# A change to a kernel

A Trainium2 kernel in raw Bass. Each change is traced through the code before it is run; then its result is given, and at the end why.

## The inputs

From the reference program:

~~~python
D_MODEL = 2048
BATCH = 1
SEQ = 256
DEPTH = 1
MEM_LEN = 256
NORM_EPS = 1e-6
DA_HEADS = 8
DA_QK_DIM = 64
DA_V_DIM = 2 * DA_QK_DIM
DA_WIDTH = DA_HEADS * DA_V_DIM
Q_BLOCK = 128
HG_HEADS = 8
HG_DK = 128
HG_DV = 128
HG_WIDTH = HG_HEADS * HG_DV
HG_CHUNK = 64
MIX_WIDTH = DA_WIDTH + HG_WIDTH
DA_Q_COLS = DA_HEADS * 2 * DA_QK_DIM
DA_K_COLS = DA_HEADS * 2 * DA_QK_DIM
DA_V_COLS = DA_WIDTH
HG_KEY_COLS = HG_HEADS * HG_DK
HG_VAL_COLS = HG_HEADS * HG_DV
IN_SIZES = (DA_Q_COLS, DA_K_COLS, DA_V_COLS, HG_KEY_COLS, HG_KEY_COLS, HG_VAL_COLS, HG_VAL_COLS)
IN_COLS = sum(IN_SIZES)
IN_SPLITS = tuple(int(v) for v in np.cumsum(IN_SIZES)[:-1])
REL_BUCKETS = 32
REL_MAX_DIST = 128
CX_HEADS = 4
CX_HEAD_DIM = 128
CX_WIDTH = CX_HEADS * CX_HEAD_DIM
FFN_HIDDEN = ((8 * D_MODEL // 3 + 255) // 256) * 256
N_MIXERS = 2
N_HEADS = 16
HEAD_DIM = 128
N_KV_GROUPS = 4
HEADS_PER_GROUP = N_HEADS // N_KV_GROUPS
CMP_BLOCK = 32
CMP_STRIDE = 16
CMP_HIDDEN = 2 * HEAD_DIM
def setup_inputs(seed=0):
    out = dict(first_inputs(seed))
    for name, value in second_inputs(seed + 1).items():
        if name != "x":
            out[name + "_2"] = value
    return out
def setup_inputs(seed=0):
    import zlib
    import numpy as np
    out = dict(_drawn_inputs(seed))
    spreads = {}
    factors = {'mix_post_g': 3.448,
     'cross_pre_g': 4.381,
     'cross_post_g': 4.263,
     'mem_norm_g': 2.83,
     'ffn_pre_g': 3.685,
     'ffn_post_g': 5.279,
     'da_subln_g': 4.14,
     'hg_onorm_g': 5.927,
     'rel_bias_2': 3.511,
     'mix_norm_g_2': 8.0,
     'ffn_norm_g_2': 6.915,
     'final_norm_g_2': 7.747,
     'cmp_pos_k_2': 8.0,
     'cmp_pos_v_2': 10.162}
    for name, (base, spread) in spreads.items():
        noise = np.random.default_rng([zlib.crc32(name.encode()), seed]).standard_normal(out[name].shape)
        drawn = base * np.exp(spread * noise) if base else spread * noise
        out[name] = __import__('jax').numpy.asarray(drawn.astype(out[name].dtype))
    for name, factor in factors.items():
        out[name] = (out[name] * factor).astype(out[name].dtype)
    return out
~~~

## The kernel

This version passes the check below. Parts that the changes do not touch are left out, as marked.

~~~python
from contextlib import ExitStack
import concourse.bass as bass
from concourse import mybir
F32 = mybir.dt.float32
F32R = mybir.dt.float32r
ALU = mybir.AluOpType
ACT = mybir.ActivationFunctionType
X = mybir.AxisListType.X
P = 128
D = 2048
T = 2
S = T * P
NB = 512
HB = 256
SLOTS = 4
UE = 1024
EPS = 1e-6
DA_H, DA_D = 8, 64
HG_H, HG_D = 8, 128
Q_DA, K_DA, V_DA, F_HG, Q_HG, I_HG, G_HG = (1024 * n for n in range(7))
# ... lines 21 to 26 left out
FH = 5632
PAIRS = FH // NB
# ... lines 29 to 33 left out
NC_, CSTR, CLEN, CHID = 15, 16, 32, 256
# ... lines 35 to 64 left out
def build(nc, a, out):
    ctx = ExitStack()
    with ctx:
        base = (nc.sbuf_base + 31) // 32 * 32
        place = {}
        def at(name, shape, offset, dt=F32):
            return nc.alloc_sbuf_tensor_at(name, shape, dt, offset=base + offset)
        o_raw, o_wh, o_wl = 0, 16384, 32768
        o_ah, o_al = 49152, 65536
        o_x, o_ga, o_gb, o_r = 81920, 98304, 106496, 114688
# ... lines 75 to 78 left out
        act_hi = at("act_hi", [P, 16, S], o_ah, F32R)
        act_lo = at("act_lo", [P, 16, S], o_al, F32R)
# ... lines 81 to 85 left out
        g_b = at("g_b", [P, D], o_gb)
        b_da = at("b_da", [P, DA_H, S], o_ga)
        ff_s = at("ff_s", [P, T, NB], o_ga)
        ff_h = at("ff_h", [P, T, NB], o_ga + 4096)
        ht_hi = at("ht_hi", [P, FKT, S], o_r, F32R)
# ... lines 91 to 97 stand in the diff
        o += 8192
        masks = at("masks", [P, 1024], o); o += 4096
        dec = at("dec", [P, LEVELS, S], o)
        junk_m1 = at("junk_m1", [P, D], o)
# ... lines 102 to 133 left out
        for n in range(2):
            if n == 1:
                post = at("post", [P, 2, CLEN], o); o += 256
# ... lines 137 to 162 left out
        ident = at("ident", [P, P], o); o += 512
# ... lines 164 to 166 left out
        sub_g = at("sub_g", [P, P], o); o += 512
# ... lines 168 to 173 left out
        ss8 = st[:, 96:104].rearrange("p (t c) -> p t c", t=T)
        ss_y = st[:, 104:106]
# ... lines 176 to 180 left out
        ss16 = st[:, 32:64]
# ... lines 182 to 185 left out
        def sem(name):
            return ctx.enter_context(nc.semaphore(name))
        raw_full = [sem(f"raw_full{n}") for n in range(SLOTS)]
        hi_done, lo_done, unit_used = sem("hi_done"), sem("lo_done"), sem("unit_used")
        pair_free = [sem("pair_free0"), sem("pair_free1")]
        consts_in, masks_in, mem_in = sem("consts_in"), sem("masks_in"), sem("mem_in")
        tables_in, ident_in = sem("tables_in"), sem("ident_in")
        x_in = [sem(f"x_in{n}") for n in range(4)]
        ga_in, gb_in, bias_in = sem("ga_in"), sem("gb_in"), sem("bias_in")
        gains_in, gains_turned, gains_ready = sem("gains_in"), sem("gains_turned"), sem("gains_ready")
        chain_a, chain_d, chain_p = sem("act_step"), sem("dve_step"), sem("pool_step")
        tab_ready, bt_ready, bt_sb, bc_sb, bt_stored = (
# ... lines 198 to 210 stand in the diff
            "out2": spec(a["nsa_w_out_2"], 8, 4),
            "ff2": spec(a["ffn_w_in_2"], 8, 22), "fo2": spec(a["ffn_w_out_2"], 22, 4),
        }
        at_unit, at_pair = 0, [0, 0]
        for name, s in gemms.items():
            s["u0"], s["pair0"] = at_unit, list(at_pair)
# ... lines 217 to 225 stand in the diff
            assert at_unit % SLOTS == 0
        def bodies(eng, s, body, step=2):
            n = s["chunks"]
# ... lines 229 to 234 left out
        def sp_unit(sp, cyc, j, src, n=UE, shape=2):
            sp.wait_ge(lo_done, (cyc + j // SLOTS) * SLOTS + j % SLOTS + 1)
            sp.dma_start(raw[:, j % SLOTS, 0:n].rearrange("p (k n) -> p k n", k=shape), src)\
              .then_inc(raw_full[j % SLOTS], 16)
        def act_unit(act, cyc, j, n=UE):
            act.wait_ge(raw_full[j % SLOTS], (cyc + j // SLOTS) * 16 + 16)
            act.wait_ge(unit_used, (cyc + j // SLOTS) * SLOTS + j % SLOTS + 1)
            nc.scalar.activation(wh[:, j % SLOTS, 0:n], raw[:, j % SLOTS, 0:n], ACT.Copy).then_inc(hi_done, 1)
        def dve_unit(dve, cyc, j, n=UE):
            dve.wait_ge(hi_done, (cyc + j // SLOTS) * SLOTS + j % SLOTS + 1)
            nc.vector.tensor_tensor(wl[:, j % SLOTS, 0:n], raw[:, j % SLOTS, 0:n],
                                    wh[:, j % SLOTS, 0:n].bitcast(F32), ALU.subtract).then_inc(lo_done, 1)
        def pe_unit(pe, cyc, j, pair, hi, lo, k0, first, last):
            pe.wait_ge(lo_done, SLOTS + (cyc + j // SLOTS) * SLOTS + j % SLOTS + 1)
            for k in range(2):
                whk = wh[:, j % SLOTS, k * NB:(k + 1) * NB]
                wlk = wl[:, j % SLOTS, k * NB:(k + 1) * NB]
                for t in range(T):
                    dst = g[:, 2 * pair + t, :]
                    h = hi[:, k0 + k, t * P:(t + 1) * P]
                    l = lo[:, k0 + k, t * P:(t + 1) * P]
                    nc.tensor.matmul(dst, h, whk, start=(first and k == 0), stop=False)
                    nc.tensor.matmul(dst, h, wlk, start=False, stop=False)
                    ins = nc.tensor.matmul(dst, l, whk, start=False, stop=(last and k == 1))
            ins.then_inc(unit_used, 1)
        def used(s, chunk):
            return SLOTS + s["u0"] + s["units"] * (chunk + 1)
        def cyc_of(s, i):
            return s["u0"] // SLOTS + i * (2 * s["units"] // SLOTS)
        def sp_gemm(sp, name, col=lambda c: c * NB):
# ... lines 265 to 270 left out
        def act_gemm(act, name, evac, turn=None, held=None, hold=False, also={}, done=0):
# ... lines 272 to 297 left out
        def act_copy_out(act, name, dst, norm=None):
            s = gemms[name]
            def evac(i, c):
                chunk = 2 * i + c
                act.wait_ge(unit_used, used(s, chunk))
                if norm is None:
                    nc.scalar.activation(dst(chunk), g[:, 2 * (c % 2):2 * (c % 2) + 2, :], ACT.Copy)\
                      .then_inc(pair_free[c % 2], 1)
                    return
                act.wait_ge(rstd_done, NORM[norm] + 1)
                for t in range(T):
                    ins = nc.scalar.activation(dst(chunk)[:, t, :], g[:, 2 * (c % 2) + t, :], ACT.Copy,
                                               scale=rstd(norm)[:, t:t + 1])
                ins.then_inc(pair_free[c % 2], 1)
            return evac
        def act_squares_out(act, name, post, junk):
            s = gemms[name]
            def evac(i, c):
                chunk = 2 * i + c
                act.wait_ge(unit_used, used(s, chunk))
                for t in range(T):
                    nc.scalar.activation(junk[:, c % 2, t, :], g[:, 2 * (c % 2) + t, :], ACT.Square,
                                         accum_out=ss8[:, t, bass.ds(chunk, 1)]).then_inc(ss_done, 1)
            return evac
        def act_squares_x(act, name, junk):
            s = gemms[name]
            def evac(i, c):
                chunk = 2 * i + c
                act.wait_ge(pair_free[c % 2], s["pair0"][c % 2] + i + (2 if c >= 0 else 1))
                for t in range(T):
                    nc.scalar.activation(junk[:, c % 2, t, :], x[:, t, bass.ds(chunk * NB, NB)], ACT.Square,
                                         accum_out=ss8[:, t, bass.ds(chunk, 1)]).then_inc(ss_done, 1)
            return evac
        def dve_gemm(dve, name, evac=None, turn=None, also={}, done=0):
# ... lines 332 to 352 left out
        def dve_scale_out(dve, name, post, y, gains):
            s = gemms[name]
            def evac(i, c, last=False):
                chunk = 2 * i + c
                dve.wait_ge(ss_done, SS[post] + T * chunk + T)
                if last:
                    link_d(dve, nc.vector.tensor_reduce(ss_y, ss8, X, ALU.add))
                    nc.vector.tensor_scalar(ss_y, ss_y, 1.0 / D, EPS, ALU.mult, ALU.add).then_inc(var_done, 1)
                dve.wait_ge(gb_in, 16 * gains)
                nc.vector.tensor_tensor(y[:, bass.ds(2 * chunk, 2), :, :],
                                        g[:, 2 * (c % 2):2 * (c % 2) + 2, :].rearrange("p t (b n) -> p b t n", b=2),
                                        g_b[:, bass.ds(chunk * NB, NB)].rearrange("p (b o n) -> p b o n", b=2, o=1)
                                        .broadcast_to([P, 2, T, HB]), ALU.mult).then_inc(pair_free[c % 2], 1)
                if last:
                    dve_rstd(dve, post)
# ... lines 368 to 373 stand in the diff
                chunk = 2 * i + c
                dve.wait_ge(unit_used, used(s, chunk))
                xc = x[:, :, bass.ds(chunk * NB, NB)]
                nc.vector.tensor_tensor(xc, g[:, 2 * (c % 2):2 * (c % 2) + 2, :], xc, ALU.add).then_inc(pair_free[c % 2], 1)
            return evac
        def pe_gemm(pe, name, hi=None, lo=None, turn=None, also={}):
            s = gemms[name]
            hi, lo = (act_hi, act_lo) if hi is None else (hi, lo)
            def body(i, chunks, first):
                for j in range(chunks * s["units"]):
                    c, u = j // s["units"], j % s["units"]
                    if u == 0:
                        pe.wait_ge(pair_free[c], s["pair0"][c] + i + 1)
# ... lines 387 to 393 left out
        NORM, SS = {}, {}
        at_ss = 0
        for n, parts in (("n1", 2), ("nmem", 2), ("post1", 8), ("ncx", 2), ("postcx", 8), ("nff", 2), ("postff", 8),
                         ("n2", 2), ("nff2", 2), ("nfin", 8)):
            NORM[n], SS[n] = len(NORM), at_ss
# ... lines 399 to 408 stand in the diff
            return st[:, 72 + 2 * NORM[name]:74 + 2 * NORM[name]]
        def act_squares(act, name, src, junk):
            for t in range(T):
                nc.scalar.activation(junk[t], src[:, t, :], ACT.Square, accum_out=ss[:, t:t + 1]).then_inc(ss_done, 1)
        def act_sqrt(act, name, sums=ss):
            act.wait_ge(var_done, NORM[name] + 1)
            nc.scalar.activation(rstd(name), sums, ACT.Sqrt).then_inc(sqrt_done, 1)
        def dve_var(dve, name):
            dve.wait_ge(ss_done, SS[name] + 2)
            nc.vector.tensor_scalar(ss, ss, 1.0 / D, EPS, ALU.mult, ALU.add).then_inc(var_done, 1)
        def dve_rstd(dve, name):
            dve.wait_ge(sqrt_done, NORM[name] + 1)
            nc.vector.reciprocal(rstd(name), rstd(name)).then_inc(rstd_done, 1)
            dve.wait_ge(rstd_done, NORM[name] + 1)
        def dve_add_block(dve, name, b):
            if name in ADDED:
                post, _, y = ADDED[name]
# ... lines 426 to 465 left out
        def pe_turn_bank(pe, name, b):
            n, src, ready = TURNS[name]
            bank = BANKS[name] + b
            ready(pe, b)
            if bank >= 4:
                pe.wait_ge(lo_evac, bank - 3)
            for k in range(2):
                for t in range(T):
                    ins = nc.tensor.transpose(m[:, bank % 4, (2 * k + t) * P:(2 * k + t + 1) * P], src(2 * b + k, t),
                                              ident[:, :])
            ins.then_inc(turned, 1)
        def act_turn_bank(act, name, b):
            bank = BANKS[name] + b
            act.wait_ge(turned, bank + 1)
            src = m[:, bank % 4, :].rearrange("p (k n) -> p k n", k=2)
            if name not in GAIN:
                nc.scalar.activation(act_hi[:, 2 * b:2 * b + 2, :], src, ACT.Copy).then_inc(hi_evac, 1)
                return
            act.wait_ge(gains_ready, 1)
            for k in range(2):
                gk = g_cols[:, 16 * GAIN[name] + 2 * b + k:16 * GAIN[name] + 2 * b + k + 1]
                ins = nc.scalar.activation(act_hi[:, 2 * b + k, :], src[:, k, :], ACT.Copy, scale=gk)
            ins.then_inc(hi_evac, 1)
        def dve_turn_bank(dve, name, b):
            bank = BANKS[name] + b
            dve.wait_ge(hi_evac, bank + 1)
            src = m[:, bank % 4, :].rearrange("p (k n) -> p k n", k=2)
            hi = act_hi[:, 2 * b:2 * b + 2, :].bitcast(F32)
            if name not in GAIN:
                nc.vector.tensor_tensor(act_lo[:, 2 * b:2 * b + 2, :], src, hi, ALU.subtract).then_inc(lo_evac, 1)
                return
            for k in range(2):
                gk = g_cols[:, 16 * GAIN[name] + 2 * b + k:16 * GAIN[name] + 2 * b + k + 1]
                ins = nc.vector.scalar_tensor_tensor(out=act_lo[:, 2 * b + k, :], in0=src[:, k, :], scalar=gk,
                                                     in1=hi[:, k, :], op0=ALU.mult, op1=ALU.subtract)
            ins.then_inc(lo_evac, 1)
        def x_rows(k, t):
            return x[:, t, k * P:(k + 1) * P]
        def after_add(name):
            return lambda pe, b: pe.wait_ge(x_done, ADDED[name][1] + 2 * b + 2)
        def after_out2(pe, b):
            c, s = b // 2, gemms["out2"]
            pe.wait_ge(pair_free[c % 2], s["pair0"][c % 2] + c // 2 + 2)
# ... lines 509 to 515 stand in the diff
            "n2": (8, x_rows, after_add("n2")),
            "mix2": (8, lambda k, t: p2[:, t, k * P:(k + 1) * P],
                     lambda pe, b: [pe.wait_ge(n_kept[l], N_H // 2 + 1) for l in LANES]),
            "nff2": (8, x_rows, after_out2),
        }
        count = {"a": 0, "d": 0}
        def turned_in(pe, name, n=8):
            pe.wait_ge(lo_evac, BANKS[name] + n)
        def link_d(dve, ins):
            count["d"] += 1
            ins.then_inc(chain_d, 1)
            dve.wait_ge(chain_d, count["d"])
# ... lines 528 to 620 left out
        hg_summed, hg_far, hg_out, hg_kept = sem("hg_summed"), sem("hg_far"), sem("hg_out"), sem("hg_kept")
# ... lines 622 to 764 left out
        def dve_hg(dve):
# ... lines 766 to 771 left out
            def head(s, h, i, c):
                def units(first, n):
# ... lines 774 to 805 left out
                for t in range(T):
# ... lines 807 to 813 left out
                    nc.vector.tensor_reduce(at3[:, t, :], mp[:, :].rearrange("p (l s) -> p s l", l=8), X, ALU.add)\
                      .then_inc(hg_summed, 1)
                units(9, 3)
# ... lines 817 to 823 stand in the diff
        da_max, da_exp, da_mixed, da_back = (lane_sems(n) for n in ("da_max", "da_exp", "da_mixed", "da_back"))
        da_at, da_out, da_kept = (lane_sems(n) for n in ("da_at", "da_out", "da_kept"))
        da_q, da_k, da_qk, da_sc, da_w = [q_s, q_s1], [k_s, k_s1], [bq, bq1], [sc_da, sc_da1], [at3, at31]
        lam_step = sem("lam_step")
        mix_sq, mix_var, mix_sqrt, mix_done = sem("mix_sq"), sem("mix_var"), sem("mix_sqrt"), sem("mix_done")
        def dve_lambda(dve):
# ... lines 830 to 833 left out
            nc.vector.tensor_scalar(sub_g[:, :], sub_g[:, :], 1.0 - LAM_INIT, None, ALU.mult).then_inc(lam_step, 1)
# ... lines 835 to 840 left out
        def pool_da(pool):
            pool.wait_ge(hg_kept, HG_H + 1)
            pool.wait_ge(pair_free[1], gemms["in1b"]["pair0"][1] + 4)
            with pool.Fori(0, DA_H // 2) as i:
                for l in LANES:
                    pool.wait_ge(da_turned[l], i + 1)
# ... lines 847 to 885 stand in the diff
                act.sem_inc(da_kept[l], 1)
# ... lines 887 to 907 stand in the diff
            steps = count["d"]
            n_steps = 5 * 2
            def link(i, k, ins):
                ins.then_inc(chain_d, 1)
                dve.wait_ge(chain_d, steps + i * n_steps + k + 1)
            with dve.Fori(0, DA_H // 2) as i:
                for l in LANES:
                    dve.wait_ge(da_scored[l], i + 1)
# ... lines 916 to 925 stand in the diff
                    nc.vector.tensor_reduce(nmx_l[l][:, 2:4], s1, X, ALU.max, negate=True).then_inc(da_max[l], 1)
                for l in LANES:
                    rc_, sc_ = rc_l[l], da_sc[l]
# ... lines 929 to 931 left out
                    nc.vector.tensor_scalar(sc_[:, P:S], sc_[:, P:S], rc_[:, 1:2], None, ALU.mult).then_inc(chain_d, 1)
                    link(i, 5 + 4 * l, nc.vector.tensor_scalar(sc_[:, 2 * S:3 * S], sc_[:, 2 * S:3 * S], rc_[:, 3:4], None,
                                                               ALU.mult))
                    nc.vector.scalar_tensor_tensor(out=sc_[:, 0:P], in0=sc_[:, 0:P], scalar=rc_[:, 0:1], in1=sc_[:, P:S],
                                                   op0=ALU.mult, op1=ALU.add).then_inc(da_mixed[l], 1)
# ... lines 937 to 969 stand in the diff
        cx_staged, cx_turned, cx_copied, cx_scored = sem("cx_staged"), sem("cx_turned"), sem("cx_copied"), sem("cx_scored")
        cx_max, cx_exp, cx_soft, cx_back = sem("cx_max"), sem("cx_exp"), sem("cx_soft"), sem("cx_back")
        cx_pt, cx_out, cx_kept = sem("cx_pt"), sem("cx_out"), sem("cx_kept")
        CX_SCALE = P ** -0.5
        def pool_cx(pool):
            pool.wait_ge(pair_free[0], gemms["cq"]["pair0"][0] + 2)
            pool.wait_ge(pair_free[1], gemms["ckv"]["pair0"][1] + 2)
            with pool.Fori(0, CX_H) as h:
                pool.wait_ge(cx_turned, h + 1)
                nc.gpsimd.tensor_copy(xq_s[:, :, :], qx[:, :, bass.ds(h * P, P)]).then_inc(cx_staged, 1)
                nc.gpsimd.tensor_copy(xk_s[:, :, :], p1[:, :, bass.ds(h * P + KV, P)]).then_inc(cx_staged, 1)
# ... lines 981 to 1006 left out
        def act_cx(act):
            act.sem_inc(cx_kept, 1)
            with act.Fori(0, CX_H) as h:
# ... lines 1010 to 1012 left out
                for t in range(T):
                    nc.scalar.activation(xp[:, t, :], m[:, 1, t * S:(t + 1) * S], ACT.Exp, bias=nmx[:, 2 + t:3 + t],
                                         scale=CX_SCALE, accum_out=sm[:, t:t + 1]).then_inc(cx_exp, 1)
# ... lines 1016 to 1047 left out
        BLK_BANKS = ((1, 2), (3, 0))
# ... lines 1049 to 1203 left out
        def n_unit(fn, eng, gi, hj, streams, first, n=1, **kw):
# ... lines 1205 to 1207 left out
        def n_split(fn, eng, gi, hj, streams, first, n=1):
            if streams:
                for u in range(4 * hj + first + AHEAD, 4 * hj + first + AHEAD + n):
                    fn(eng, nr["u0"] // SLOTS + 2 * gi, u)
# ... lines 1212 to 1287 left out
        def act_n(act):
            for l in LANES:
                act.sem_inc(n_kept[l], 1)
            def group(gi, streams):
                for hj in range(HPG // 2):
# ... lines 1293 to 1301 left out
                    for l in LANES:
                        sc_ = n_sc[l]
                        act.wait_ge(n_max[l], i + 1)
                        for o1, w, n in SEG:
                            nc.scalar.activation(sc_[:, o1:o1 + w], sc_[:, o1:o1 + w], ACT.Exp, bias=nmx_l[l][:, n:n + 1],
                                                 accum_out=sm_l[l][:, n:n + 1]).then_inc(n_exp[l], 1)
# ... lines 1308 to 1314 left out
                    if hj == 1 and streams:
                        act.wait_ge(unit_used, used(nr, gi))
                        for t in range(T):
                            ins = nc.scalar.activation(p2[:, t, bass.ds(gi * NB + NB, NB)], g[:, t, :], ACT.Copy,
                                                       scale=rstd("n2")[:, t:t + 1])
# ... lines 1320 to 1326 left out
        def dve_n(dve):
# ... lines 1328 to 1330 left out
            def link(i, k, ins):
                ins.then_inc(chain_d, 1)
                dve.wait_ge(chain_d, steps + i * n_steps + k + 1)
            def group(gi, streams):
                for hj in range(HPG // 2):
                    i = gi * 2 + hj
                    n_split(dve_unit, dve, gi, hj, streams, 0)
                    for l in LANES:
# ... lines 1339 to 1341 left out
                        s0 = sc_[:, 0:S].rearrange("p (i n) -> p i n", i=2)
                        s1 = sc_[:, S:3 * S].rearrange("p (i n) -> p i n", i=2)
# ... lines 1344 to 1348 left out
                        link(i, 2 * l, nc.vector.tensor_tensor(s1, bk[2].rearrange("p (i n) -> p i n", i=2),
                                                               bias.broadcast_to([P, 2, S]), ALU.add))
                        mx = nmx_l[l][:, 0:6].rearrange("p (t b) -> p t b", b=3)
                        nc.vector.tensor_reduce(mx[:, :, 0], sc, X, ALU.max, negate=True)
# ... lines 1353 to 1359 stand in the diff
                        link(i, 4 + 2 * l, nc.vector.tensor_scalar(rc_[:, 0:6], sm_l[l][:, 0:6], 1e-30, None, ALU.max))
                        link(i, 5 + 2 * l, nc.vector.reciprocal(rc_[:, 0:6], rc_[:, 0:6]))
                        gv = gate[:, :, :].rearrange("p t (b h) -> p t b h", b=3)[:, :, :, bass.ds(2 * i + l, 1)]
                        nc.vector.tensor_tensor(rc_[:, 0:6].rearrange("p (t b) -> p t b", b=3),
                                                rc_[:, 0:6].rearrange("p (t b) -> p t b", b=3),
                                                gv.rearrange("p t b o -> p t (b o)"), ALU.mult).then_inc(n_gated[l], 1)
                        dve.wait_ge(n_gated[l], i + 1)
# ... lines 1367 to 1373 stand in the diff
            return bass.AP(tensor=ap1.tensor, offset=ap1.offset, ap=[[0, P], [1, n]])
        block = ctx.enter_context(nc.Block())
        @block.sync
        def _(sp):
# ... lines 1378 to 1381 left out
            sp.dma_start(ident[:, :], a["c_ident"]).then_inc(ident_in, 16)
            sp.dma_start(x[:, :, 0:NB], a["x"].rearrange("(t p) d -> p t d", p=P)[:, :, 0:NB]).then_inc(x_in[0], 16)
# ... lines 1384 to 1386 left out
                sp.dma_start(x[:, :, n * NB:(n + 1) * NB], a["x"].rearrange("(t p) d -> p t d", p=P)[:, :, n * NB:(n + 1) * NB])\
                  .then_inc(x_in[n], 16)
            sp_gemm(sp, "in1f", lambda c: c * NB + F_HG)
            sp_gemm(sp, "in1g", lambda c: c * NB + G_HG)
# ... lines 1391 to 1396 stand in the diff
            sp_gemm_cols(sp, "ff1")
            sp_gemm(sp, "fo1")
            sp_gemm(sp, "in2c", lambda c: c * NB + KC)
# ... lines 1400 to 1406 left out
            for t in range(T):
                sp.wait_ge(fin_done, t + 1)
# ... lines 1409 to 1411 left out
        def _(pool):
# ... lines 1413 to 1415 left out
            for n, k in enumerate(("lambda_q1", "lambda_k1", "lambda_q2", "lambda_k2")):
                pool.dma_start(lam4[:, n, :], bcast(a[k], DA_D)).then_inc(consts_in, 16)
# ... lines 1418 to 1421 left out
            rows = bt[:, :]
            skewed = bass.AP(tensor=rows.tensor, offset=rows.offset + P - 1, ap=[list(rows.ap[0]), [-1, P], [1, S]])
            pool.dma_start(dram_bias, skewed).then_inc(bt_stored, 16)
            pool_hg(pool)
            pool.wait_ge(bt_stored, 16)
            pool.wait_ge(lo_evac, BANKS["nmem"] + 8)
# ... lines 1428 to 1434 stand in the diff
            pool.dma_start(g_b[:, :], bcast(a["ffn_post_g"], D)).then_inc(gb_in, 16)
            pool.wait_ge(lo_evac, BANKS["n2"] + 8)
            for n, k in enumerate(("cmp_pos_k_2", "cmp_pos_v_2")):
                pool.dma_start(pos_s[:, n, :], a[k]).then_inc(cmp_in, 16)
            for n, k in enumerate(("cmp_w2_k_2", "cmp_w2_v_2")):
                pool.dma_start(w2[:, n, :, :], a[k].rearrange("(k p) d -> p k d", p=P)).then_inc(cmp_in, 16)
            pool.wait_ge(unit_used, SLOTS + cp["u0"] + 12)
            pool.dma_start(b_n[:, :, :], dram_bias[DA_H:DA_H + N_H].rearrange("h p k -> p h k")).then_inc(bias_in, 16)
            pool_n(pool)
            pool.wait_ge(lo_evac, BANKS["ff2"] + 2 * PAIRS)
            pool.dma_start(g_a[:, :], bcast(a["final_norm_g_2"], D)).then_inc(ga_in, 16)
        @block.tensor
        def _(pe):
# ... lines 1448 to 1459 left out
            nc.tensor.transpose(g[:, 2, 0:6 * 16], g_rows[:, :], ident[0:6 * 16, 0:6 * 16]).then_inc(gains_turned, 1)
            pe.wait_ge(gains_ready, 1)
            pe.wait_ge(bt_sb, 1)
            pe.wait_ge(bc_sb, 1)
            pe_gemm(pe, "in1f", turn="n1")
# ... lines 1465 to 1470 stand in the diff
            pe_cx(pe)
            pe_gemm(pe, "co", turn="cx")
            pe_ffn_in(pe, "ff1", "nff")
# ... lines 1474 to 1487 left out
        def _(act):
# ... lines 1489 to 1491 left out
            nc.scalar.activation(bt[:, :], g[0:24, 0, :], ACT.Copy).then_inc(bt_sb, 1)
# ... lines 1493 to 1499 left out
            act_gemm(act, "in1q", act_copy_out(act, "in1q", lambda c: p1[:, :, bass.ds(c * NB + Q_HG, NB)], "n1"),
                     held=lambda: g_out(1, -1), also=with_q)
            act_lambda(act)
# ... lines 1503 to 1511 stand in the diff
            act_cx(act)
            act_gemm(act, "co", act_squares_out(act, "co", "postcx", junk_r), "cx", done=SLOTS)
            act_sqrt(act, "postcx", ss_y)
# ... lines 1515 to 1531 left out
        def _(dve):
# ... lines 1533 to 1539 left out
            with_g, with_q = dve_gates(dve)
            dve_gemm(dve, "in1f", turn="n1")
            dve_gemm(dve, "in1g", also=with_g)
            dve_gemm(dve, "in1q", also=with_q)
# ... lines 1544 to 1552 stand in the diff
            dve_gemm(dve, "co", dve_scale_out(dve, "co", "postcx", y_r, 2), "cx", done=SLOTS)
            dve_ffn_in(dve, "ff1", "nff")
            dve_gemm(dve, "fo1", dve_scale_out(dve, "fo1", "postff", y_a, 3))
            dve_gemm(dve, "in2c", turn="n2")
# ... lines 1557 to 1598 left out
~~~

## The check

Each version is built for the chip and then run in the instruction-level simulator with its race detector on. The run must end, and the outputs must be finite and agree with the reference within bounds. A version can fail by a data race, a semaphore race, a deadlock, NaN or inf, wrong values, a read of memory that it has not written, or a refusal by the build. The simulator fills memory that was never written with NaN and refuses most reads of bytes that still belong to an earlier tile.

## Change 1, to the kernel above

~~~diff
--- before.py
+++ after.py
@@ -91,7 +91,7 @@
         ht_lo = at("ht_lo", [P, FKT, S], o_r + FKT * S * 4, F32R)
         junk_r = at("junk_r", [P, 2, T, NB], o_r)
         junk_x = at("junk_x", [P, T, D], o_r + 16384)
-        y_r = at("y_r", [P, 8, T, HB], o_r + 45056)
+        y_r = at("y_r", [P, 8, T, HB], o_r + 57344)
         p1 = at("p1", [P, T, IN1], o_r)
         o = o_r + 57344
         kk = at("kk", [P, T, 1024], o)
@@ -198,13 +198,14 @@
             sem("tab_ready"), sem("bt_ready"), sem("bt_sb"), sem("bc_sb"), sem("bt_stored"))
         ss_done, var_done, sqrt_done, rstd_done = sem("ss_done"), sem("var_done"), sem("sqrt_done"), sem("rstd_done")
         turned, hi_evac, lo_evac = sem("turned"), sem("hi_evac"), sem("lo_evac")
-        x_done, fin_done = sem("x_done"), sem("fin_done")
+        x_done, y_scaled, fin_done = sem("x_done"), sem("y_scaled"), sem("fin_done")
         out_done = sem("out_done")
         def spec(w, units, chunks):
             return {"w": w.rearrange("(k p) n -> p k n", p=P), "units": units, "chunks": chunks}
         gemms = {
             "in1f": spec(a["w_in"], 8, 2), "in1g": spec(a["w_in"], 8, 2), "in1q": spec(a["w_in"], 8, 4), "in1b": spec(a["w_in"], 8, 6),
-            "ckv": spec(a["w_ckv"], 8, 2), "out1": spec(a["w_out"], 8, 4), "cq": spec(a["w_cq"], 8, 1), "co": spec(a["w_co"], 2, 4),
+            "ckv": spec(a["w_ckv"], 8, 2), "out1h": spec(a["w_out"], 4, 4), "out1": spec(a["w_out"], 4, 4),
+            "cq": spec(a["w_cq"], 8, 1), "co": spec(a["w_co"], 2, 4),
             "ff1": spec(a["w_ffn_in"], 8, 22), "fo1": spec(a["w_ffn_out"], 22, 4),
             "in2c": spec(a["nsa_w_in_2"], 8, 2), "in2k": spec(a["nsa_w_in_2"], 8, 4), "cmp": {"units": 20, "chunks": 0},
             "in2q": spec(a["nsa_w_in_2"], 8, 1), "in2r": spec(a["nsa_w_in_2"], 8, 3),
@@ -217,9 +218,9 @@
             if name == "cmp":
                 at_unit += 20
                 at_pair = [at_pair[0] + 1, at_pair[1] + 1]
-            elif name == "in2r":
-                at_unit += 24
-                at_pair = [at_pair[0] + 3, at_pair[1]]
+            elif name in ("out1h", "in2r"):
+                at_unit += s["units"] * s["chunks"]
+                at_pair = [at_pair[0] + s["chunks"], at_pair[1]]
             else:
                 at_unit += s["units"] * s["chunks"]
                 at_pair = [at_pair[0] + (s["chunks"] + 1) // 2, at_pair[1] + s["chunks"] // 2]
@@ -368,6 +369,38 @@
                     dve.wait_ge(pair_free[0], s["pair0"][0] + s["chunks"] // 2 + 1)
                     dve.wait_ge(pair_free[1], s["pair0"][1] + s["chunks"] // 2 + 1)
             return evac
+        def half_of_mixer(chunk):
+            return p1[:, :, bass.ds(chunk * NB + Q_HG, NB)]
+        def act_squares_y(act, name, y, junk):
+            s = gemms[name]
+            def evac(i, c):
+                chunk = 2 * i + c
+                act.wait_ge(pair_free[c % 2], s["pair0"][c % 2] + i + (2 if c >= 0 else 1))
+                for t in range(T):
+                    nc.scalar.activation(junk[:, c % 2, t, :].rearrange("p (b n) -> p b n", b=2),
+                                         y[:, bass.ds(2 * chunk, 2), t, :], ACT.Square,
+                                         accum_out=ss8[:, t, bass.ds(chunk, 1)]).then_inc(ss_done, 1)
+            return evac
+        def dve_halves_out(dve, name, post, y, gains):
+            s = gemms[name]
+            def evac(i, c, last=False):
+                chunk = 2 * i + c
+                yc = y[:, bass.ds(2 * chunk, 2), :, :]
+                dve.wait_ge(unit_used, used(s, chunk))
+                nc.vector.tensor_tensor(yc, g[:, 2 * (c % 2):2 * (c % 2) + 2, :].rearrange("p t (b n) -> p b t n", b=2),
+                                        half_of_mixer(chunk).rearrange("p t (b n) -> p b t n", b=2), ALU.add)\
+                  .then_inc(pair_free[c % 2], 1)
+                dve.wait_ge(ss_done, SS[post] + T * chunk + T)
+                if last:
+                    link_d(dve, nc.vector.tensor_reduce(ss_y, ss8, X, ALU.add))
+                    nc.vector.tensor_scalar(ss_y, ss_y, 1.0 / D, EPS, ALU.mult, ALU.add).then_inc(var_done, 1)
+                dve.wait_ge(gb_in, 16 * gains)
+                nc.vector.tensor_tensor(yc, yc, g_b[:, bass.ds(chunk * NB, NB)].rearrange("p (b o n) -> p b o n", b=2, o=1)
+                                        .broadcast_to([P, 2, T, HB]), ALU.mult).then_inc(y_scaled, 1)
+                if last:
+                    dve_rstd(dve, post)
+                    dve.wait_ge(y_scaled, 4)
+            return evac
         def dve_add_out(dve, name):
             s = gemms[name]
             def evac(i, c, last=False):
@@ -399,10 +432,11 @@
             at_ss += parts
         BANKS = {}
         bank_at = 0
-        for n, banks in (("n1", 8), ("nmem", 8), ("mix1", 8), ("ncx", 8), ("cx", 2), ("nff", 8), ("ff1", 2 * PAIRS),
+        for n, banks in (("n1", 8), ("nmem", 8), ("mixh", 4), ("mix1", 4), ("ncx", 8), ("cx", 2), ("nff", 8), ("ff1", 2 * PAIRS),
                          ("n2", 8), ("mix2", 8), ("nff2", 8), ("ff2", 2 * PAIRS)):
             BANKS[n] = bank_at
             bank_at += banks
+        BANKS["mixh"] -= 4
         GAIN = {"n1": 0, "nmem": 1, "ncx": 2, "nff": 3, "n2": 4, "nff2": 5}
         ADDED = {"ncx": ("post1", 0, y_r), "nff": ("postcx", 16, y_r), "n2": ("postff", 32, y_a)}
         def rstd(name):
@@ -509,7 +543,8 @@
         TURNS = {
             "n1": (8, x_rows, lambda pe, b: pe.wait_ge(x_in[b // 2], 16)),
             "nmem": (8, lambda k, t: memx[:, t, k * P:(k + 1) * P], lambda pe, b: pe.wait_ge(mem_in, 16)),
-            "mix1": (8, lambda k, t: mixed_rows(k, t), lambda pe, b: pe.wait_ge(mix_done, 2 if b < 4 else 4)),
+            "mixh": (8, lambda k, t: mixed_rows(k, t), lambda pe, b: pe.wait_ge(mix_done, 2)),
+            "mix1": (4, lambda k, t: mixed_rows(k, t), lambda pe, b: pe.wait_ge(mix_done, 4)),
             "ncx": (8, x_rows, after_add("ncx")),
             "cx": (2, lambda k, t: qx[:, t, k * P:(k + 1) * P], lambda pe, b: pe.wait_ge(cx_kept, CX_H + 1)),
             "nff": (8, x_rows, after_add("nff")),
@@ -817,7 +852,7 @@
             hg_heads(dve, head, dve_turn_bank)
             count["d"] += HG_H
         LANES = range(2)
-        banks = [m, g]
+        banks = [[m[:, 0, :], m[:, 1, :], m[:, 2, :]], [m[:, 3, :], g[:, 2, :], g[:, 3, :]]]
         def lane_sems(name):
             return [sem(f"{name}{l}") for l in LANES]
         da_staged, da_turned, da_copied, da_scored = (lane_sems(n) for n in ("da_staged", "da_turned", "da_copied", "da_scored"))
@@ -847,39 +882,48 @@
                     for dst, col in ((da_q[l], Q_DA), (da_k[l], K_DA)):
                         nc.gpsimd.tensor_copy(dst[:, :, :], p1[:, :, bass.ds((2 * i + l) * P + col, P)])\
                           .then_inc(da_staged[l], 1)
+        oh = gemms["out1h"]
+        def sp_half(sp):
+            with sp.Fori(0, DA_H // 2) as i:
+                for u in range(4):
+                    sp_unit(sp, oh["u0"] // SLOTS + i, u, oh["w"][:, 8 + 2 * u:10 + 2 * u, bass.ds(i * NB, NB)])
         def pe_da(pe):
             pe.wait_ge(hg_kept, HG_H + 1)
             for l in LANES:
                 pe.sem_inc(da_turned[l], 1)
             with pe.Fori(0, DA_H // 2) as i:
+                pe.wait_ge(pair_free[0], oh["pair0"][0] + i + 1)
                 for l in LANES:
                     pe.wait_ge(da_staged[l], 2 * i + 2)
                     pe.wait_ge(da_kept[l], i + 1)
                     for n, src in enumerate((da_q[l], da_k[l])):
                         for t in range(T):
-                            ins = nc.tensor.transpose(banks[l][:, 0, (2 * n + t) * P:(2 * n + t + 1) * P], src[:, t, :],
+                            ins = nc.tensor.transpose(banks[l][0][:, (2 * n + t) * P:(2 * n + t + 1) * P], src[:, t, :],
                                                       ident[:, :])
                     ins.then_inc(da_turned[l], 1)
+                pe_unit(pe, oh["u0"] // SLOTS + i, 0, 0, act_hi, act_lo, 8, True, False)
                 for l in LANES:
                     pe.wait_ge(da_copied[l], i + 1)
                     for q0, keys in ((0, P), (P, S)):
                         for j in range(2):
                             r = slice(j * DA_D, (j + 1) * DA_D)
-                            ins = nc.tensor.matmul(banks[l][:, 1 + j, q0:q0 + keys], da_qk[l][r, q0:q0 + P],
+                            ins = nc.tensor.matmul(banks[l][1 + j][:, q0:q0 + keys], da_qk[l][r, q0:q0 + P],
                                                    da_qk[l][r, S:S + keys], start=(q0 == 0), stop=(q0 != 0),
                                                    skip_group_check=True)
                     ins.then_inc(da_scored[l], 1)
+                for u in range(1, 4):
+                    pe_unit(pe, oh["u0"] // SLOTS + i, u, 0, act_hi, act_lo, 8 + 2 * u, False, u == 3)
                 for l in LANES:
                     pe.wait_ge(da_mixed[l], 2 * i + 2)
                     for n, o1 in enumerate((0, S, S + P)):
-                        ins = nc.tensor.transpose(banks[l][:, 3, n * P:(n + 1) * P], da_sc[l][:, o1:o1 + P], ident[:, :])
+                        ins = nc.tensor.transpose(banks[l][0][:, n * P:(n + 1) * P], da_sc[l][:, o1:o1 + P], ident[:, :])
                     ins.then_inc(da_back[l], 1)
                 for l in LANES:
                     pe.wait_ge(da_at[l], i + 1)
                     v = [p1[:, t, bass.ds((2 * i + l) * P + V_DA, P)] for t in range(T)]
-                    nc.tensor.matmul(banks[l][:, 0, 0:P], da_w[l][:, 0, :], v[0], start=True, stop=True)
-                    nc.tensor.matmul(banks[l][:, 0, P:S], da_w[l][:, 1, :], v[0], start=True, stop=False)
-                    nc.tensor.matmul(banks[l][:, 0, P:S], da_w[l][:, 2, :], v[1], start=False, stop=True)\
+                    nc.tensor.matmul(banks[l][1][:, 0:P], da_w[l][:, 0, :], v[0], start=True, stop=True)
+                    nc.tensor.matmul(banks[l][1][:, P:S], da_w[l][:, 1, :], v[0], start=True, stop=False)
+                    nc.tensor.matmul(banks[l][1][:, P:S], da_w[l][:, 2, :], v[1], start=False, stop=True)\
                       .then_inc(da_out[l], 1)
         def act_da(act):
             for l in LANES:
@@ -887,21 +931,26 @@
             with act.Fori(0, DA_H // 2) as i:
                 for l in LANES:
                     act.wait_ge(da_turned[l], i + 2)
-                    nc.scalar.activation(da_qk[l][:, :], banks[l][:, 0, :], ACT.Copy).then_inc(da_copied[l], 1)
+                    nc.scalar.activation(da_qk[l][:, :], banks[l][0], ACT.Copy).then_inc(da_copied[l], 1)
                 for l in LANES:
                     act.wait_ge(da_max[l], 2 * i + 2)
                     for n, (o1, w) in enumerate(((0, P), (P, P), (S, S), (2 * S, S))):
                         nc.scalar.activation(da_sc[l][:, o1:o1 + w], da_sc[l][:, o1:o1 + w], ACT.Exp,
                                              bias=nmx_l[l][:, n:n + 1], accum_out=sm_l[l][:, n:n + 1])\
                           .then_inc(da_exp[l], 1)
+                for u in range(4, 7):
+                    act_unit(act, oh["u0"] // SLOTS + i, u)
                 for l in LANES:
                     act.wait_ge(da_back[l], i + 1)
-                    nc.scalar.activation(da_w[l][:, :, :], banks[l][:, 3, 0:3 * P].rearrange("p (a n) -> p a n", a=3), ACT.Copy)\
+                    nc.scalar.activation(da_w[l][:, :, :], banks[l][0][:, 0:3 * P].rearrange("p (a n) -> p a n", a=3), ACT.Copy)\
                       .then_inc(da_at[l], 1)
+                act.wait_ge(unit_used, used(oh, i))
+                nc.scalar.activation(half_of_mixer(i), g[:, 0:2, :], ACT.Copy).then_inc(pair_free[0], 1)
+                act_unit(act, oh["u0"] // SLOTS + i, 7)
                 for l in LANES:
                     act.wait_ge(da_out[l], i + 1)
                     nc.scalar.activation(p1[:, :, bass.ds((2 * i + l) * P, P)],
-                                         banks[l][:, 0, 0:S].rearrange("p (t d) -> p t d", t=T), ACT.Copy)\
+                                         banks[l][1][:, 0:S].rearrange("p (t d) -> p t d", t=T), ACT.Copy)\
                       .then_inc(da_kept[l], 1)
         def dve_da(dve):
             dve.wait_ge(bias_in, 16)
@@ -916,10 +965,11 @@
                     bias = b_da[:, bass.ds(2 * i + l, 1), :]
                     s0 = da_sc[l][:, 0:S].rearrange("p (i n) -> p i n", i=2)
                     s1 = da_sc[l][:, S:3 * S].rearrange("p (i n) -> p i n", i=2)
-                    nc.vector.scalar_tensor_tensor(out=s0, in0=banks[l][:, 1:3, 0:P], scalar=DA_D ** -0.5,
+                    pair = (m[:, 1:3, :], g[:, 2:4, :])[l]
+                    nc.vector.scalar_tensor_tensor(out=s0, in0=pair[:, :, 0:P], scalar=DA_D ** -0.5,
                                                    in1=bias[:, :, P:S].broadcast_to([P, 2, P]),
                                                    op0=ALU.mult, op1=ALU.add)
-                    link(i, l, nc.vector.scalar_tensor_tensor(out=s1, in0=banks[l][:, 1:3, P:P + S], scalar=DA_D ** -0.5,
+                    link(i, l, nc.vector.scalar_tensor_tensor(out=s1, in0=pair[:, :, P:P + S], scalar=DA_D ** -0.5,
                                                               in1=bias.broadcast_to([P, 2, S]),
                                                               op0=ALU.mult, op1=ALU.add))
                     nc.vector.tensor_reduce(nmx_l[l][:, 0:2], s0, X, ALU.max, negate=True).then_inc(da_max[l], 1)
@@ -937,33 +987,37 @@
                     nc.vector.scalar_tensor_tensor(out=sc_[:, S:2 * S], in0=sc_[:, S:2 * S], scalar=rc_[:, 2:3],
                                                    in1=sc_[:, 2 * S:3 * S], op0=ALU.mult, op1=ALU.add)\
                       .then_inc(da_mixed[l], 1)
+                for u in range(4, 8):
+                    dve_unit(dve, oh["u0"] // SLOTS + i, u)
             count["d"] += DA_H // 2 * n_steps
         HALVES = ((Q_DA, K_DA), (Q_HG, I_HG))
-        def act_mix_norm(act):
-            for l in LANES:
-                act.wait_ge(da_kept[l], DA_H // 2 + 1)
-            act.wait_ge(hg_kept, HG_H + 1)
-            for src, junk in HALVES:
-                nc.scalar.activation(p1[:, :, junk:junk + 1024], p1[:, :, src:src + 1024], ACT.Square).then_inc(mix_sq, 1)
-            act.wait_ge(mix_var, 1)
-            nc.scalar.activation(ss16, ss16, ACT.Sqrt).then_inc(mix_sqrt, 1)
-        def dve_mix_norm(dve):
-            s3 = ss16.rearrange("p (n t h) -> p n t h", n=2, t=T)
-            for n, (src, junk) in enumerate(HALVES):
-                dve.wait_ge(mix_sq, n + 1)
-                link_d(dve, nc.vector.tensor_reduce(
-                    s3[:, n], p1[:, :, junk:junk + 1024].rearrange("p t (h d) -> p t h d", d=P), X, ALU.add))
-            nc.vector.tensor_scalar(ss16, ss16, 1.0 / P, EPS, ALU.mult, ALU.add).then_inc(mix_var, 1)
-            dve.wait_ge(mix_sqrt, 1)
-            link_d(dve, nc.vector.reciprocal(ss16, ss16))
-            for n, (src, junk) in enumerate(HALVES):
-                for t in range(T):
-                    rows = p1[:, t, src:src + 1024].rearrange("p (h d) -> p h d", d=P)
-                    scale = s3[:, n, t, :].rearrange("p (h o) -> p h o", o=1).broadcast_to([P, 8, P])
-                    gain = (p1[:, t, G_HG:G_HG + 1024].rearrange("p (h d) -> p h d", d=P) if n else
-                            sub_g[:, :].rearrange("p (o d) -> p o d", o=1).broadcast_to([P, 8, P]))
-                    link_d(dve, nc.vector.tensor_tensor(rows, rows, scale, ALU.mult))
-                    nc.vector.tensor_tensor(rows, rows, gain, ALU.mult).then_inc(mix_done, 1)
+        def act_mix_norm(act, n):
+            if n:
+                act.wait_ge(hg_kept, HG_H + 1)
+            else:
+                for l in LANES:
+                    act.wait_ge(da_kept[l], DA_H // 2 + 1)
+            src, junk = HALVES[n]
+            nc.scalar.activation(p1[:, :, junk:junk + 1024], p1[:, :, src:src + 1024], ACT.Square).then_inc(mix_sq, 1)
+            act.wait_ge(mix_var, 2 - n)
+            nc.scalar.activation(ss16[:, 16 * n:16 * n + 16], ss16[:, 16 * n:16 * n + 16], ACT.Sqrt).then_inc(mix_sqrt, 1)
+        def dve_mix_norm(dve, n):
+            s16 = ss16[:, 16 * n:16 * n + 16]
+            s3 = s16.rearrange("p (t h) -> p t h", t=T)
+            src, junk = HALVES[n]
+            dve.wait_ge(mix_sq, 2 - n)
+            link_d(dve, nc.vector.tensor_reduce(
+                s3, p1[:, :, junk:junk + 1024].rearrange("p t (h d) -> p t h d", d=P), X, ALU.add))
+            nc.vector.tensor_scalar(s16, s16, 1.0 / P, EPS, ALU.mult, ALU.add).then_inc(mix_var, 1)
+            dve.wait_ge(mix_sqrt, 2 - n)
+            link_d(dve, nc.vector.reciprocal(s16, s16))
+            for t in range(T):
+                rows = p1[:, t, src:src + 1024].rearrange("p (h d) -> p h d", d=P)
+                scale = s3[:, t, :].rearrange("p (h o) -> p h o", o=1).broadcast_to([P, 8, P])
+                gain = (p1[:, t, G_HG:G_HG + 1024].rearrange("p (h d) -> p h d", d=P) if n else
+                        sub_g[:, :].rearrange("p (o d) -> p o d", o=1).broadcast_to([P, 8, P]))
+                link_d(dve, nc.vector.tensor_tensor(rows, rows, scale, ALU.mult))
+                nc.vector.tensor_tensor(rows, rows, gain, ALU.mult).then_inc(mix_done, 1)
         def mixed_rows(k, t):
             col = k * P if k < 8 else Q_HG + (k - 8) * P
             return p1[:, t, col:col + P]
@@ -1353,7 +1407,6 @@
                         nc.vector.tensor_reduce(mx[:, 0, 1:3], s0, X, ALU.max, negate=True)
                         link(i, 2 * l + 1, nc.vector.tensor_reduce(mx[:, 1, 1:3], s1, X, ALU.max, negate=True))
                         nc.vector.tensor_scalar(nmx_l[l][:, 0:6], nmx_l[l][:, 0:6], 1e29, None, ALU.min).then_inc(n_max[l], 1)
-                    n_split(dve_unit, dve, gi, hj, streams, 1)
                     for l in LANES:
                         sc_, rc_ = n_sc[l], rc_l[l]
                         dve.wait_ge(n_exp[l], 6 * i + 6)
@@ -1367,7 +1420,7 @@
                         for o1, w, n in SEG:
                             nc.vector.tensor_scalar(sc_[:, o1:o1 + w], sc_[:, o1:o1 + w], rc_[:, n:n + 1], None, ALU.mult)\
                               .then_inc(n_soft[l], 1)
-                    n_split(dve_unit, dve, gi, hj, streams, 2, 2)
+                    n_split(dve_unit, dve, gi, hj, streams, 1, 3)
             n_groups(dve, group)
             count["d"] += N_H // 2 * n_steps
         def bcast(ap1, n):
@@ -1391,6 +1444,7 @@
             sp_gemm(sp, "in1q", lambda c: c * NB + Q_HG)
             sp_gemm(sp, "in1b")
             sp_gemm(sp, "ckv")
+            sp_half(sp)
             sp_gemm(sp, "out1")
             sp_gemm(sp, "cq")
             sp_gemm(sp, "co")
@@ -1428,7 +1482,7 @@
             pool.dma_start(b_da[:, :, :], dram_bias[0:DA_H].rearrange("h p k -> p h k")).then_inc(bias_in, 16)
             pool.dma_start(g_b[:, :], bcast(a["mix_post_g"], D)).then_inc(gb_in, 16)
             pool_da(pool)
-            pool.wait_ge(pair_free[1], gemms["out1"]["pair0"][1] + 3)
+            pool.wait_ge(y_scaled, 4)
             pool.dma_start(g_b[:, :], bcast(a["cross_post_g"], D)).then_inc(gb_in, 16)
             pool_cx(pool)
             pool.wait_ge(pair_free[1], gemms["co"]["pair0"][1] + 3)
@@ -1465,6 +1519,9 @@
             pe_gemm(pe, "in1g")
             pe_gemm(pe, "in1q")
             pe_hg(pe)
+            for b in range(4, 8):
+                pe_turn_bank(pe, "mixh", b)
+            turned_in(pe, "mixh", 8)
             pe_da(pe)
             pe_gemm(pe, "out1", turn="mix1")
             pe_gemm(pe, "cq", turn="ncx")
@@ -1503,9 +1560,12 @@
             act.wait_ge(bt_stored, 16)
             ahead(act_unit, act, "in1b", SLOTS)
             act_hg(act)
+            act_mix_norm(act, 1)
+            for b in range(4, 8):
+                act_turn_bank(act, "mixh", b)
             act_da(act)
-            act_mix_norm(act)
-            act_gemm(act, "out1", act_squares_out(act, "out1", "post1", junk_r), "mix1", done=SLOTS)
+            act_mix_norm(act, 0)
+            act_gemm(act, "out1", act_squares_y(act, "out1", y_r, junk_r), "mix1", done=SLOTS)
             act_sqrt(act, "post1", ss_y)
             act_gemm(act, "cq", act_copy_out(act, "cq", cols(qx), "ncx"), "ncx")
             ahead(act_unit, act, "co", SLOTS)
@@ -1544,9 +1604,12 @@
             dve_lambda(dve)
             ahead(dve_unit, dve, "in1b", SLOTS)
             dve_hg(dve)
+            dve_mix_norm(dve, 1)
+            for b in range(4, 8):
+                dve_turn_bank(dve, "mixh", b)
             dve_da(dve)
-            dve_mix_norm(dve)
-            dve_gemm(dve, "out1", dve_scale_out(dve, "out1", "post1", y_r, 1), "mix1", done=SLOTS)
+            dve_mix_norm(dve, 0)
+            dve_gemm(dve, "out1", dve_halves_out(dve, "out1", "post1", y_r, 1), "mix1", done=SLOTS)
             dve_gemm(dve, "cq", turn="ncx")
             ahead(dve_unit, dve, "co", SLOTS)
             dve_cx(dve)
~~~

### Trace

1. Hunks in order.
- `y_r` moves from `o_r + 45056` to `o_r + 57344`, 16384 bytes.
- New semaphore `y_scaled`. `out1` becomes `out1h` (4 units, 4 chunks) and `out1` (4, 4). The pair count of `out1h` goes all to pair 0.
- New `half_of_mixer`, `act_squares_y`, `dve_halves_out`.
- BANKS and TURNS: `mixh` (4 banks, base lowered by 4) and `mix1` (4).
- PSUM of the two lanes: m0, m1, m2 and m3, g2, g3.
- `sp_half`; `pe_da`, `act_da`, `dve_da` carry the units of `out1h`, accumulated in g0, g1.
- Mixer norm split by half; `mix_sq`, `mix_var`, `mix_sqrt` waits become `2 - n`.
- `dve_n`: unit 1 moves to the later `n_split(…, 1, 3)`.
- Pool waits on `y_scaled`; the callers are re-ordered.

2. Unit numbering. `out1h` adds 4*4 = 16 units and `out1` 16, 32 together as before, so later `u0` values stand and the SLOTS assert holds. For `in2r`, 8*3 = 24 and pair +3 are the old constants. `out1` adds 2 and 2 pairs; `out1h` adds 4 to pair 0.

3. Stream through the DA loop. `sp_half` at trip i loads units u0+4i+0..3, with weight rows `8 + 2 * u:10 + 2 * u`. ACT and DVE at trip i split j = 4..7, which are the units of chunk i+1. Who splits units 0..3 of chunk 0? The old `out1` call had `done=SLOTS` with no `ahead` call after `act_hg`, so the left-out HG loop already ran four units beyond `ckv`; those four are now `out1h` chunk 0, and SP issues them in that place. At i = 3, j = 4..7 are `out1` units 0..3, which matches `done=SLOTS` there.

4. Does the DA loop deadlock? Trip i:
- PE waits `pair_free[0]` at `oh["pair0"][0] + i + 1`: one prime plus i copies by ACT. It uses unit 0, then writes scores, then units 1 to 3, all split in the trip before.
- ACT `act_unit` 4, 5, 6 need units 0, 1, 2 used. PE reaches these after the scores, without needing `da_mixed`.
- SP for unit 4 needs the `lo_done` of unit 0, already given.
- ACT then copies `da_back`, waits for all four units, copies the half and does unit 7, which needs unit 3 used.
- DVE's units 4..7 come after its mixing; unit 7 needs ACT's, which needs `da_back`, which needs `da_mixed`, already incremented.

Trips 0, 2 and 3 go the same way. No cycle.

5. PSUM in the loop. g0, g1 hold the open group: start at unit 0, k = 0, stop at u = 3. The lanes touch neither bank. The Trainium skill's PSUM page has `first_mm` clear a whole bank per quadrant; no other start lands in g0 or g1, so the partial sums survive. Lane bank [0] is refilled by the back transposes after `da_copied` and da_mixed. Bank [1] takes the outputs after `da_at`, when DVE has finished with the scores. The second start there clears bits of columns 0:P, but that group has ended. The next trip's transposes wait `da_kept[l] >= i + 1`. Closed.

6. `mixh` banks. nmem ends at 15, so bank indices are 12+4..12+7 = 16..19, and `mix1` takes 20..23; `ncx` stays at 24. Bank 16 waits `lo_evac >= 13`. act_hi slices 2b are 8..15, the k range `pe_unit` reads with k0 = 8 + 2u. `mixed_rows(8..15)` is Q_HG. Is act_hi still read by `ckv` matmuls? ACT writes it only after `turned`, incremented by PE transposes issued after them; the TensorE page states matmuls complete in program order. `turned_in(pe, "mixh", 8)` waits 12+8 = 20, so all four banks are evacuated before DA reuses m.

7. Norm counts. n = 1 first: `mix_sq` 1, `mix_var` 1, `mix_sqrt` 1, `mix_done` 2. Then n = 0: 2, 2, 2, 4. The waits read 2-n = 1 then 2, and `mixh` waits 2, `mix1` 4. DVE's dependent steps go through `link_d`, and `dve_da` takes `steps = count["d"]` after the first half. Halves use ss16 columns 0:16 and 16:32. The junk I_HG is dead after `hg_kept`; K_DA after both `da_kept`.

8. The half's storage. `half_of_mixer(i)` covers columns 4096+512i, so 4096..6143 in all: Q_HG and I_HG. ACT overwrites chunk 0 after the mixh transposes (trip 0 follows `lo_evac`). G_HG at 6144 is untouched. Where KV lies is left out, but the passing code needs KV to survive the old junk writes into K_DA and I_HG and the live Q_DA, V_DA, Q_HG, G_HG, so it does not lie in 4096..6143.

9. Why `y_r` moved: old bytes 45056 on are p1 t=1 column (45056-28672)/4 = 4096, the half itself. The new 57344..73728 begins where kk does, after p1. kk, masks and dec are named there; whether some buffer in left-out lines shares the bytes cannot be formed. HG is over before the first write: DVE's add waits PE units that follow `mix_done` 4. In ff1, `ht_lo` spans 45056 onwards and covered the old place too; DVE reads `y_r` before the first hidden chunk exists.

10. New evacuation. DVE waits `unit_used`, adds g (PSUM) and p1 (SBUF) into yc: one PSUM input, legal. It increments `pair_free`; ACT waits pair0+i+2 = prime + (i+1) frees, squares yc, and increments `ss_done`. DVE waits SS+2*chunk+2, then scales yc in place: both the read-after-write and the write-after-read are ordered through ACT. p1's half is visible because PE's chunk 0 waited on all four copies through `pair_free[0]`. The last chunk links the reduction and waits `y_scaled` 4 before y is read by `ncx`. junk_r is p1 t=0 columns 0..2047, written after the mix1 transposes.

11. Could ACT and DVE block each other here? ACT's evac now waits on DVE's, and DVE's end waits on ACT's. The placement in `act_gemm` and `dve_gemm` is left out. Each direction occurs separately in the existing evac helpers: `act_squares_x` waits on DVE's frees, `dve_scale_out` on `ss_done`. Together they suggest both evacs stand at compatible points, though at 4 units it is unseen. This stays the residual risk.

12. g_b: Pool now waits `y_scaled >= 4`, since `pair_free` no longer marks the gain read. Correct, as the scale increments it per chunk.

13. `dve_n`: units 0, then 1..3, still four per trip in order. `act_n` needs `n_max` for the exps, and split units serve PE later if AHEAD is SLOTS; AHEAD's line is left out. No printed wait between the old and new place asks for unit 1's `lo_done`.

14. Weighing: counts, banks and ordering agree everywhere printed. The riskiest new access is the in-place scaling of yc against ACT's squares, closed by `dve.wait_ge(ss_done, SS[post] + T * chunk + T)`. Doubt remains over evac placement and the bytes under the new `y_r`. The forecast is a pass.

Verdict before the run: it passes the check (chance of passing: 75 in 100).

### Result

The version passed the check.

## Why change 1 passed

A near version failed with a data race:

~~~text
RaceCondition: Single-core race (core 0)
READ(g_b_59) without proper synchronization with prior op WRITE(g_b_59) that updates gb_in to 32, but this READ only waited on gb_in >= 16. The prior op is SDMA packets on SWDGE queue 0 (qPoolDynamic) engines 0,1,2,3,4,5,6,7,8,9,10,11,12,13,14,15 (#12 on engine 0).
Prior Instruction I-1730 :  PL DMACopy wait:S[pair_free1]>=11 out=[dt.float32@g_b_59_set:[[2048, 128], [1, 2048]]] in=[dt.float32@in_cross_post_g_set:[[0, 128], [1, 2048]]] queue=qPoolDynamic mode=Copy oob_is_err=True cce_op=AluOpType.bypass single_packet=False ant_dge_precooked=False  update:S[gb_in]+=16
[cut]
~~~

From that version to this one:

~~~diff
--- before.py
+++ after.py
@@ -1483,5 +1483,5 @@
             pool.dma_start(g_b[:, :], bcast(a["mix_post_g"], D)).then_inc(gb_in, 16)
             pool_da(pool)
-            pool.wait_ge(pair_free[1], gemms["out1"]["pair0"][1] + 3)
+            pool.wait_ge(y_scaled, 4)
             pool.dma_start(g_b[:, :], bcast(a["cross_post_g"], D)).then_inc(gb_in, 16)
             pool_cx(pool)
~~~

It passes because Pool refills `g_b` only when every read of the old gains has finished. That is where the near version broke. In the kernel before the change, `dve_scale_out` put `pair_free` on the multiply by `g_b` itself, so Pool's wait on `pair_free[1]` covered the last read. `dve_halves_out` frees the pair on the add; the multiply by `g_b` comes later and increments `y_scaled`.

The near version kept `pair_free[1]` at `gemms["out1"]["pair0"][1] + 3`. The pairs before `out1` are 1+1+2+3+1 = 8, so the wait is 11, as in the message's `S[pair_free1]>=11`. It is met by chunk 3's add, before that chunk's multiply. Pool then writes `cross_post_g`, taking `gb_in` to 32, while a read that waited on 16 is still open. The part of the message shown does not print the reading instruction; it is likely chunk 3's multiply, after `dve.wait_ge(gb_in, 16 * gains)` with gains 1.

With `pool.wait_ge(y_scaled, 4)` the count is met only after all four multiplies. The deciding rule comes from the code and the message: a buffer's refill behind another engine's compute readers, with no barrier between, must wait on an increment that shows the last read has finished, such as one carried by its last reader. The later refill, after `co`, may still use `pair_free[1]`, since `co` keeps `dve_scale_out`. Whether the near version's gains would be spoiled on a chip was not run.

The trace in hindsight. The forecast was right. Step 12 decided it: `pair_free` "no longer marks the gain read", and `y_scaled` does. Step 14 nevertheless ranked the in-place scaling of yc as riskiest; the near version failed on `g_b`.

One clause is false. Step 4 says of units 0, 1 and 2 that "PE reaches these after the scores"; unit 0 is used before the scores and only units 1 to 3 after, as the same step's first item has it. The no-cycle finding is unaffected.

Steps 3, 8, 9, 11 and 13 leaned on left-out lines: the four units split ahead, KV, the bytes under the new `y_r`, the evac placement and AHEAD. The pass shows that none of these broke the run in the simulator; it does not show the lines themselves.

To carry over. When a change moves a pair-free increment from a multiply to an earlier add, check every DMA refill that used that count to mean the multiply's gain buffer had been read.
